# A change to a kernel

A Trainium2 kernel in raw Bass. Each change is traced through the code before it is run; then its result is given, and at the end why.

## The inputs

From the reference program:

~~~python
D_MODEL = 2048
BATCH = 1
SEQ = 256
DEPTH = 1
D_MIX = D_MODEL
D_LRU = D_MIX // 2
D_RWKV = D_MIX - D_LRU
LRU_HEADS = 8
LRU_HEAD_DIM = D_LRU // LRU_HEADS
CONV_WIDTH = 4
LRU_C = 8.0
RWKV_HEAD_DIM = 64
RWKV_HEADS = D_RWKV // RWKV_HEAD_DIM
DECAY_LORA = 64
AAA_LORA = 64
GATE_LORA = 160
RWKV_COLS = 3 * D_RWKV + DECAY_LORA + AAA_LORA + GATE_LORA
IN_COLS = 2 * D_LRU + RWKV_COLS
PEER_HEADS = 8
PEER_NKEYS = 128
PEER_EXPERTS = PEER_NKEYS * PEER_NKEYS
PEER_DQ = 256
PEER_DHALF = PEER_DQ // 2
PEER_TOPK = 16
PEER_BLOCK = 128
NORM_EPS = 1e-6
GN_EPS = 64e-5
kernel_name = "hybrid_rglru_rwkv7_peer"
~~~

The reference program's inputs, by name, type and shape:

~~~text
x: float32 [1, 256, 2048]
norm1_g: float32 [1, 2048]
w_in: float32 [1, 2048, 5408]
conv_w: float32 [1, 4, 1024]
conv_b: float32 [1, 1024]
lru_wa: float32 [1, 8, 128, 128]
lru_ba: float32 [1, 1024]
lru_wi: float32 [1, 8, 128, 128]
lru_bi: float32 [1, 1024]
lru_lambda: float32 [1, 1024]
rwkv_mu: float32 [1, 3360]
rwkv_w0: float32 [1, 1024]
rwkv_w2: float32 [1, 64, 1024]
rwkv_a0: float32 [1, 1024]
rwkv_a2: float32 [1, 64, 1024]
rwkv_g2: float32 [1, 160, 1024]
rwkv_k_k: float32 [1, 1024]
rwkv_k_a: float32 [1, 1024]
rwkv_r_k: float32 [1, 16, 64]
rwkv_lnx_w: float32 [1, 1024]
rwkv_lnx_b: float32 [1, 1024]
w_out: float32 [1, 2048, 2048]
norm2_g: float32 [1, 2048]
peer_wq: float32 [1, 2048, 2048]
peer_keys: float32 [1, 8, 2, 128, 128]
peer_u: float32 [1, 16384, 2048]
peer_v: float32 [1, 16384, 2048]
normf_g: float32 [2048]
~~~

## The kernel

This version passes the check below. Parts that the changes do not touch are left out, as marked.

~~~python
from contextlib import ExitStack
import numpy as np
import concourse.bass as bass
from concourse import mybir
F32 = mybir.dt.float32
F32R = mybir.dt.float32r
U32 = mybir.dt.uint32
BF16 = mybir.dt.bfloat16
ALU = mybir.AluOpType
ACT = mybir.ActivationFunctionType
AX_X = mybir.AxisListType.X
P = 128
SEQ = 256
NT2 = SEQ // P
D = 2048
KC = D // P
PIECE = 1024
D_LRU = 1024
CT = D_LRU // P
# ... lines 20 to 22 left out
NKEY = 128
HEADS = 8
TOPK = 16
NR = 5
# ... lines 27 to 30 left out
COLS = {}
# ... lines 32 to 37 left out
NCOL = _at
# ... lines 39 to 49 left out
N_Q = KC
N_U = NKEY
N_V = NKEY
T_OUT = N_IN
T_Q = T_OUT + N_OUT
# ... lines 55 to 63 stand in the diff
RWKV_JOBS = ["zw", "za", "gate", "ss", "kb", "bsum", "vt", "bt", "kt",
             "m1_0", "m2_0", "m1_2", "m2_2", "m3_0", "m1_1", "m2_1", "m1_3", "m2_3", "m3_1"]
for _lv in range(1, 6):
    RWKV_JOBS += [f"y{_lv}_0", f"y{_lv}_1"]
    for _half in range(2):
        RWKV_JOBS += [f"{_kind}{_lv}_{_half}" for _kind in (("t", "tt") if _lv < 5 else ("tt",))]
# ... lines 70 to 72 left out
def psum_plan():
# ... lines 74 to 77 left out
    for g in range(GROUPS):
        for t in MARKS[g]:
            names.append(("tile", t, t % 2))
        for job in RWKV_JOBS:
            names.append((job, g, 2 + ring % 6))
            ring += 1
    for c in range(CT):
        for kind in ("lr", "li"):
            names.append((kind, c, 2 + ring % 6))
# ... lines 87 to 89 left out
    for t in range(N_Q):
        names.append(("tile", T_Q + t, (T_Q + t) % 2))
        names.append(("sub", t, 2 + t % 4))
    for t in range(N_U):
# ... lines 94 to 101 stand in the diff
        plan[name, i] = (bank, uses[bank])
        uses[bank] += 1
    return plan
PLAN = psum_plan()
def full_counts():
    counts, out = [0] * 8, {}
    for (name, i), (bank, _) in PLAN.items():
        if name not in ("tile", "out", "peer"):
# ... lines 110 to 112 left out
FULLS = full_counts()
def hybrid_layer_kernel(nc, a, out):
    ctx = ExitStack()
    with ctx:
        sems = {}
        def sem(name):
            if name not in sems:
                sems[name] = ctx.enter_context(nc.semaphore(name))
            return sems[name]
        base = [16512]
        def at(name, shape, dt, offset):
            return nc.alloc_sbuf_tensor_at(name, shape, dt, offset=offset)
        def place(name, shape, dt=F32):
            size = 4 * int(np.prod(shape[1:]))
            t = at(name, shape, dt, base[0])
            base[0] += (size + 31) // 32 * 32
            return t
        raw_at = base[0]
        raw = [place(f"raw{i}", [P, PIECE]) for i in range(NR)]
        lo = [at(f"lo{i}", [P, PIECE], F32R, raw_at + 4 * PIECE * i) for i in range(NR)]
        hi = [place(f"hi{i}", [P, PIECE], F32R) for i in range(NR)]
# ... lines 134 to 139 stand in the diff
        scal = place("scal", [P, 64])
# ... lines 141 to 146 stand in the diff
        end = ARENA + 4 * ARENA_F
        identb = at("identb", [P, P], BF16, end)
        assert end + 256 <= nc.sbuf_usable_end, (end, nc.sbuf_usable_end)
        def ar(name, first, shape, dt=F32):
            assert first + int(np.prod(shape[1:])) <= ARENA_F, name
            return at(name, shape, dt, ARENA + 4 * first)
        actg = ar("actg", 0, [P, NKEY, SEQ])
        f = [0]
        def nx(name, shape, dt=F32):
            t = ar(name, f[0], shape, dt)
            f[0] += int(np.prod(shape[1:]))
# ... lines 158 to 204 left out
        x_sb = ar("x_sb", group_at, [P, NT2, D])
        h0 = ar("h0", group_at + 4096, [P, NT2, D])
        h_tmp = ar("h_tmp", group_at + 8192, [P, 2, 512])
        yL_hi = ar("yL_hi", group_at, [P, CT, SEQ], F32R)
        yL_lo = ar("yL_lo", group_at + 2048, [P, CT, SEQ], F32R)
        lr = ar("lr", group_at + 4096, [P, CT, SEQ])
        li = ar("li", group_at + 6144, [P, CT, SEQ])
        la = ar("la", group_at + 8192, [P, CT, SEQ])
        lt = ar("lt", group_at + 10240, [P, CT, SEQ])
        x2 = ar("x2", 0, [P, NT2, D])
# ... lines 215 to 221 stand in the diff
        tk_cand2 = ar("tk_cand2", TK + 896, [P, TOPK * TOPK])
        tk_sv = ar("tk_sv", TK + 1152, [P, 2, TOPK])
        tk_si = ar("tk_si", TK + 1184, [P, 2, TOPK], U32)
        tk_pos = ar("tk_pos", TK + 1216, [P, TOPK], U32)
        tk_ab = ar("tk_ab", TK + 1232, [P, 2, TOPK], U32)
        sif = ar("sif", TK + 1280, [P, NT2, 2, HEADS, TOPK])
        abf = ar("abf", TK + 1792, [P, NT2, 2, HEADS, TOPK])
        best = ar("best", TK + 2304, [P, NT2, HEADS, TOPK])
        sel = ar("sel", TK + 2560, [P, NT2, 3, HEADS * TOPK])
# ... lines 231 to 240 stand in the diff
        ps = ctx.enter_context(nc.psum_tensor("ps", [P, 8, 512], F32))
        x2_dram = nc.dram_tensor("x2_spill", (P, NT2 * D), F32, kind="Internal").ap()
        full = [sem(f"bank_full{i}") for i in range(8)]
        free = [sem(f"bank_free{i}") for i in range(8)]
        raw_in = [sem(f"raw_in{i}") for i in range(NR)]
        hi_done, lo_done, mm_done = sem("hi_done"), sem("lo_done"), sem("mm_done")
        block = ctx.enter_context(nc.Block())
        def col(name, i=0, n=1):
            first = COLS[name][0] + i
            return cols[:, first:first + n]
# ... lines 251 to 257 left out
        def bank(name, i):
            return ps[:, PLAN[name, i][0]]
        def freed(name, i):
            return free[PLAN[name, i][0]]
        def wait_full(eng, name, i):
            b, n = PLAN[name, i]
            if name == "tile":
                eng.wait_ge(mm_done, 2 * i + 2)
            else:
                eng.wait_ge(full[b], FULLS[name, i])
        def wait_free(eng, name, i):
            b, n = PLAN[name, i]
            if n:
                eng.wait_ge(free[b], n)
# ... lines 272 to 277 stand in the diff
                return lora[:, c]
            return rkv[(c // 2) % 2][:, "rkv".index(kind), c % 2]
        @block.sync
        def _(sync):
# ... lines 282 to 285 left out
            sync.dma_start(iota[:, :], a["consts"][:, P:2 * P]).then_inc(sem("iota_in"), 16)
            def load(n, src):
                if n >= NR:
                    sync.wait_ge(mm_done, n - NR + 1)
                sync.dma_start(raw[n % NR][:, :], src).then_inc(raw_in[n % NR], 16)
# ... lines 291 to 306 left out
            for c in range(N_OUT):
                ch = (c + CT) % KC
                for half in range(2):
                    load(2 * (T_OUT + c) + half,
                         a["w_out"][ch * P:(ch + 1) * P, half * PIECE:(half + 1) * PIECE])
# ... lines 312 to 314 left out
            for t in range(N_Q):
                for half in range(2):
                    load(2 * (T_Q + t) + half, a["wq"][t, half])
                if t == 0:
                    sync.wait_ge(sem("x2_done"), 8)
# ... lines 320 to 345 stand in the diff
            outv = out.rearrange("o (t p) d -> p (o t) d", p=P)
            for t in range(NT2):
                sync.wait_ge(sem("y_done"), t + 1)
                sync.dma_start(outv[:, t], xr[:, t]).then_inc(sem("out_sent"), 16)
            sync.wait_ge(sem("out_sent"), 16 * NT2)
        @block.scalar
        def _(act):
# ... lines 353 to 362 stand in the diff
                nc.scalar.activation(sd, ssq, ACT.Sqrt, scale=1.0 / D, bias=eps_c).then_inc(
                    sem("sd_done"), 1)
            def turned_hi(name, tmp):
                for j in range(8):
                    act.wait_ge(sem(f"{name}_tmp"), j + 1)
                    nc.scalar.activation(hT_hi[:, 2 * j:2 * j + 2, :].rearrange("p c t -> p (c t)"),
                                         tmp[:, j % 2], ACT.Copy).then_inc(sem(f"{name}_hi"), 1)
# ... lines 370 to 376 left out
            def result(t):
# ... lines 378 to 380 left out
                if kind == "xb":
                    if c:
                        act.wait_ge(sem("conv_done"), c)
                    nc.scalar.activation(xpad[:, 3:3 + SEQ], pb, ACT.Copy).then_inc(freed("tile", t), 1)
                elif kind == "gate":
                    nc.scalar.activation(gate[:, c], pb, ACT.Copy).then_inc(freed("tile", t), 1)
# ... lines 387 to 407 left out
            for g in range(GROUPS):
# ... lines 409 to 427 left out
                nc.scalar.activation(gT[:, :, :].rearrange("p c t -> p (c t)"), bank("gate", g),
                                     ACT.Copy).then_inc(freed("gate", g), 1)
# ... lines 430 to 442 left out
                for name, dst in (("vt", Vt), ("bt", Bt), ("kt", Kt)):
                    wait_full(act, name, g)
                    nc.scalar.activation(dst[:, :, :, :].rearrange("p c k t -> p (c k t)"),
                                         bank(name, g), ACT.Copy).then_inc(freed(name, g), 1)
                m()
                for lv in range(1, 6):
                    for half in range(2):
                        for name, dst in (("t", Tm), ("tt", TT)):
# ... lines 451 to 454 left out
                            nc.scalar.activation(
                                dst[:, 4 * half:4 * half + 4].rearrange("p a b -> p (a b)"),
                                bank(job, g), ACT.Copy).then_inc(freed(job, g), 1)
                m()
                for c in range(4):
# ... lines 460 to 462 left out
                    nc.scalar.activation(Rm[rows, :, :].rearrange("p a b -> p (a b)"),
                                         bank(f"r{c}", g)[rows, 0:256], ACT.Copy).then_inc(
# ... lines 465 to 470 left out
                nc.scalar.activation(yR_hi[:, 2 * g:2 * g + 2, :], yT[:, :, :], ACT.Copy).then_inc(
# ... lines 472 to 498 left out
            nc.scalar.activation(yL_hi[:, :, :], lt[:, :, :], ACT.Copy).then_inc(sem("yL_hi"), 1)
# ... lines 500 to 503 left out
            def scores_out(t):
                wait_full(act, "sub", t)
                nc.scalar.activation(sub[:, :, t, :], bank("sub", t)[:, 0:2 * P].rearrange(
                    "p (a b) -> p a b", a=2), ACT.Copy).then_inc(freed("sub", t), 1)
            for t in range(N_Q):
                hi_piece(2 * (T_Q + t) + 2)
                hi_piece(2 * (T_Q + t) + 3)
                if t >= 2:
                    scores_out(t - 2)
                wait_full(act, "tile", T_Q + t)
                nc.scalar.activation(qT[t % 2][:, :], bank("tile", T_Q + t)[:, 0:SEQ], ACT.Copy).then_inc(
                    freed("tile", T_Q + t), 1)
# ... lines 516 to 526 stand in the diff
                    actg[:, bass.ds(it * NR + b, 1), :].rearrange("p a b -> p (a b)"),
# ... lines 528 to 536 stand in the diff
                u_body(it)
            act.wait_ge(sem("best_sub"), 1)
            nc.scalar.activation(best[:, :, :, :], best[:, :, :, :], ACT.Exp).then_inc(
                sem("best_exp"), 1)
            with act.Fori(U_EXP // NR, U_FIRST // NR) as it:
                u_body(it)
            for i in range(3):
                wait_full(act, "idx", i)
                nc.scalar.activation(idxT[:, i], bank("idx", i)[:, 0:SEQ], ACT.Copy).then_inc(
                    freed("idx", i), 1)
            with act.Fori(U_FIRST // NR, N_U // NR) as it:
# ... lines 548 to 566 stand in the diff
                                     bias=eps_c).then_inc(sem("sd_done"), 1)
        @block.vector
        def _(dve):
            chain = [0]
            V = nc.vector
            def link(ins):
                chain[0] += 1
                ins.then_inc(sem("dve_chain"), 1)
                dve.wait_ge(sem("dve_chain"), chain[0])
            def mark(ins, name, value):
                ins.then_inc(sem(name), 1)
                dve.wait_ge(sem(name), value)
# ... lines 579 to 586 stand in the diff
                return V.tensor_scalar(o, i, s1, s2, op0, op1) if op1 is not None else \
                    V.tensor_scalar(o, i, s1, None, op0)
            def stt(o, i0, s, i1, op0, op1):
                return V.scalar_tensor_tensor(out=o, in0=i0, scalar=s, in1=i1, op0=op0, op1=op1)
            def normalise(i, x, h):
                for t in range(NT2):
                    mark(V.tensor_tensor_reduce(out=h[:, t], in0=x[:, t], in1=x[:, t], scale=1.0,
                                                scalar=0.0, op0=ALU.mult, op1=ALU.add,
# ... lines 595 to 597 left out
                for t in range(NT2):
                    link(ts(h[:, t], x[:, t], rs[:, t:t + 1], None, ALU.mult))
                dve.sem_inc(sem("rows_done"), 1)
            def turned_lo(i, name, job, tmp, gain):
                for j in range(9):
# ... lines 603 to 608 left out
                    if j:
# ... lines 610 to 612 left out
                        V.tensor_tensor(hT_lo[:, 2 * q:2 * q + 2, :].rearrange("p c t -> p (c t)"),
                                        tmp[:, q % 2], hT_hi[:, 2 * q:2 * q + 2, :].bitcast(F32).rearrange(
                                            "p c t -> p (c t)"), ALU.subtract).then_inc(freed(job, q), 1)
                        wait_read(dve, job, q)
                dve.sem_inc(sem("hT_done"), 1)
# ... lines 618 to 684 left out
            for g in range(GROUPS):
# ... lines 686 to 745 left out
                for half in range(2):
# ... lines 747 to 753 left out
                    wait_full(dve, f"m3_{half}", g)
# ... lines 755 to 801 left out
                dve.sem_inc(sem("y_rows_done"), 1)
# ... lines 803 to 815 left out
            wait_read(dve, "lr", CT - 1)
            mark(ts(lr[:, :, :], lr[:, :, :], 0.5, 0.5, ALU.mult, ALU.add), "lr_sig", 1)
            wait_read(dve, "li", CT - 1)
# ... lines 819 to 840 left out
            dve.wait_ge(mm_done, 2 * T_Q)
            for i in range(8):
                xs = x2[:, i // 4, (i % 4) * 512:(i % 4 + 1) * 512]
                V.tensor_tensor(xs, xs, bank("out", i), ALU.add).then_inc(freed("out", i), 1)
                wait_read(dve, "out", i)
                dve.sem_inc(sem("x2_done"), 1)
# ... lines 847 to 856 left out
            def head_steps(h, t):
                steps = []
                for p in range(2):
                    steps += top16(tk_sv[:, p], tk_si[:, p], sub[:, t, 2 * h + p, :], tk_s[:, :])
                def sums():
                    link(V.tensor_copy(sif[:, t, :, h, :], tk_si[:, :, :]))
                    link(V.tensor_tensor(
                        tk_cand[:, :, :], tk_sv[:, 0].unsqueeze(2).broadcast_to([P, TOPK, TOPK]),
                        tk_sv[:, 1].unsqueeze(1).broadcast_to([P, TOPK, TOPK]), ALU.add))
                def places():
                    link(ts(tk_ab[:, 0], tk_pos[:, :], 4, None, ALU.logical_shift_right))
                    link(ts(tk_ab[:, 1], tk_pos[:, :], 15, None, ALU.bitwise_and))
                    link(V.tensor_copy(abf[:, t, :, h, :], tk_ab[:, :, :]))
                steps.append(sums)
                steps += top16(best[:, t, h], tk_pos, tk_cand[:, :, :].rearrange("p a b -> p (a b)"),
# ... lines 872 to 889 stand in the diff
                steps.append(lambda t=t: link(V.tensor_tensor(
                    best[:, t], best[:, t], sm[:, t].unsqueeze(2).broadcast_to([P, HEADS, TOPK]),
                    ALU.subtract)))
            steps.append(lambda: dve.sem_inc(sem("best_sub"), 1))
            for t in range(NT2):
                for p in range(2):
                    def one_hot(t=t, p=p):
                        link(V.tensor_tensor(
                            oneh[:, :, :],
                            abf[:, t, p].rearrange("p h k -> p (h k)").unsqueeze(2).broadcast_to(
                                [P, HEADS * TOPK, TOPK]),
# ... lines 901 to 907 left out
                    def total(t=t, p=p):
                        link(V.tensor_reduce(sel[:, t, p], oneh[:, :, :], AX_X, ALU.add))
                    steps += [one_hot, keys, total]
            def softmax():
                dve.wait_ge(sem("best_exp"), 1)
                for t in range(NT2):
                    link(V.tensor_reduce(sm[:, t], best[:, t], AX_X, ALU.add))
                    link(V.reciprocal(sm[:, t], sm[:, t]))
                    link(V.tensor_tensor(
                        sel[:, t, 2].rearrange("p (h k) -> p h k", h=HEADS), best[:, t],
# ... lines 918 to 993 stand in the diff
                dve.wait_ge(sem("ssq_done"), 4 + t + 1)
            for t in range(NT2):
# ... lines 996 to 1000 left out
        def _(pe):
            def mm(o, lhsT, rhs, start, stop):
                return nc.tensor.matmul(o, lhsT, rhs, start=start, stop=stop, skip_group_check=True)
            def project(n, o):
                half = n % 2
                for k in range(8):
                    kc = 8 * half + k
                    wh, wl = (w[n % NR][:, k * P:(k + 1) * P] for w in (hi, lo))
                    mm(o, wh, hT_hi[:, kc], half == 0 and k == 0, False)
                    mm(o, wh, hT_lo[:, kc], False, False)
                    ins = mm(o, wl, hT_hi[:, kc], False, half == 1 and k == 7)
                ins.then_inc(mm_done, 1)
            def tile(t):
                wait_free(pe, "tile", t)
# ... lines 1015 to 1028 stand in the diff
                    wait_free(pe, job, j)
                    for c in range(2):
                        for t in range(NT2):
# ... lines 1032 to 1035 left out
                    ins.then_inc(full[PLAN[job, j][0]], 1)
# ... lines 1037 to 1046 left out
            for g in range(GROUPS):
# ... lines 1048 to 1054 left out
                def done(ins, name):
                    ins.then_inc(full[PLAN[name, g][0]], 1)
# ... lines 1057 to 1110 left out
                def scores(name, hl, src):
                    hp, c = slice(64 * (hl % 2), 64 * (hl % 2) + 64), hl // 2
                    o = job(name)
                    for t in range(NT2):
                        tok = slice(t * P, (t + 1) * P)
# ... lines 1116 to 1118 left out
                for par in range(2):
# ... lines 1120 to 1124 left out
                    for c in range(2):
                        for t in range(NT2):
                            tok = slice(t * P, (t + 1) * P)
# ... lines 1128 to 1133 left out
                for lv in range(1, 6):
                    for half in range(2):
                        o = job(f"y{lv}_{half}")
                        if lv > 1:
                            wait_read(pe, f"t{lv - 1}_{half}", g)
# ... lines 1139 to 1143 left out
                    for half in range(2):
                        wait_read(pe, f"y{lv}_{half}", g)
                        if lv > 1:
                            wait_read(pe, f"tt{lv - 1}_{half}", g)
# ... lines 1148 to 1162 left out
                for c in range(4):
                    rows, t = slice(64 * (c % 2), 64 * (c % 2) + 64), c // 2
                    tok = slice(t * P, (t + 1) * P)
# ... lines 1166 to 1212 left out
            pe.wait_ge(sem("conv_done"), CT)
            for c in range(CT):
                for q, name in enumerate(("lr", "li")):
                    wait_free(pe, name, c)
                    mm(bank(name, c)[:, 0:SEQ], wai[:, q, c], xc[:, c], True, True).then_inc(
                        full[PLAN[name, c][0]], 1)
# ... lines 1219 to 1221 left out
            for c in range(N_OUT):
                yh, yl = (yR_hi, yR_lo) if c < CT else (yL_hi, yL_lo)
                if c == CT:
                    pe.wait_ge(sem("yL_lo"), 1)
# ... lines 1226 to 1232 stand in the diff
            pe.wait_ge(sem("hT_done"), 2)
            pe.wait_ge(sem("keys_in"), 16)
            def key_scores(t):
                wait_free(pe, "sub", t)
                wait_read(pe, "tile", T_Q + t)
                for tt in range(NT2):
                    ins = mm(bank("sub", t)[:, tt * P:(tt + 1) * P], qT[t % 2][:, tt * P:(tt + 1) * P],
                             keysT[:, t], tt == 0, tt == 1)
                ins.then_inc(full[PLAN["sub", t][0]], 1)
            for t in range(N_Q):
                tile(T_Q + t)
# ... lines 1244 to 1257 stand in the diff
                for t in range(NT2):
# ... lines 1259 to 1289 stand in the diff
    same = (t // CHUNK) == (s // CHUNK)
    def pairs(lv):
        return ((t >> (lv + 1)) == (s >> (lv + 1))) & ((t >> lv) % 2 == 1) & ((s >> lv) % 2 == 0)
# ... lines 1293 to 1295 left out
    assert len(masks) == N_MASK
    reset = np.ones((P, 8, 65))
    reset[:, :, 0] = 0
    parts = [eye, np.broadcast_to(s, (P, P))] + masks + [reset.reshape(P, -1)]
# ... lines 1300 to 1309 left out
def kernel(**inputs):
# ... lines 1311 to 1317 left out
    for t, (kind, c) in enumerate(ORDER):
        first = starts[kind] + c * P
# ... lines 1320 to 1329 left out
        "peer_u": _tiles(i["peer_u"][0].T), "peer_v": i["peer_v"][0].reshape(NKEY, NKEY, D),
# ... lines 1331 to 1347 left out
~~~

## The check

Each version is built for the chip and then run in the instruction-level simulator with its race detector on. The run must end, and the outputs must be finite and agree with the reference within bounds. A version can fail by a data race, a semaphore race, a deadlock, NaN or inf, wrong values, a read of memory that it has not written, or a refusal by the build. The simulator fills memory that was never written with NaN and refuses most reads of bytes that still belong to an earlier tile. The race detector takes semaphore waits and drains, with what follows from them, as order. Queue order serves between TensorE's matmuls and transposes, except in the row-tile case below; on another engine it does not order a compute instruction's write after an earlier compute instruction's read, whatever the distance. It also counts as data races, when nothing orders them, two engines on one PSUM bank and 32-partition quadrant, reads included; two matmuls from different row tiles of one tiling mode into one bank and quadrant; and two Pool instructions in which different Q7 cores both read or both write the same 16 partitions, the cores being counted from each operand's start partition. A wait on an engine's compute instruction covers its earlier compute instructions. Most reads of SBUF or PSUM bytes last written under another tensor's name are refused, padding included.

## Change 1, to the kernel above

~~~diff
--- before.py
+++ after.py
@@ -55,9 +55,14 @@
 T_U = T_Q + N_Q
 T_V = T_U + N_U
 N_MASK = 11
-N_G = SEQ // 4
-U_FIRST = 95
-U_EXP = 75
+TOPK_TILE = 95
+U_EXP = 50
+U_FIRST = 65
+I_EARLY = 64
+N_LATE = NKEY - I_EARLY
+N_G2 = SEQ // 2
+N_G4 = SEQ // 4
+LATE_BANK = {-1: 5, 0: 4, 1: 5, 2: 6, 3: 7, 4: 5}
 SHIFTED = [t for t, (kind, _) in enumerate(ORDER) if kind in ("lora", "r", "k", "v")]
 MU = {t: {"r": 0, "k": CT, "v": 2 * CT, "lora": 3 * CT}[ORDER[t][0]] + ORDER[t][1] for t in SHIFTED}
 MARKS = [range(9, 18), range(18, 27), range(27, 36), range(36, N_IN)]
@@ -94,8 +99,6 @@
         names.append(("tile", T_U + t, t % NR))
     for i in range(3):
         names.append(("idx", i, NR + i))
-    for i in range(SEQ // 4):
-        names.append(("gm", i, 2 + i % 4))
     names += [("peer", i, i) for i in range(8)]
     uses, plan = [0] * 8, {}
     for name, i, bank in names:
@@ -134,6 +137,7 @@
         hT_at = base[0]
         hT_hi = place("hT_hi", [P, KC, SEQ], F32R)
         hT_lo = place("hT_lo", [P, KC, SEQ], F32R)
+        cols_at = base[0]
         cols = place("cols", [P, NCOL])
         ident = place("ident", [P, P])
         iota = place("iota", [P, P])
@@ -141,6 +145,7 @@
         idx_at = base[0]
         idxT = place("idxT", [P, 3, SEQ])
         xpad = at("xpad", [P, SEQ + 3], F32, idx_at + 1024)
+        mshift_at = base[0]
         mshift = [place(f"mshift{i}", [P, 1 + SEQ]) for i in range(2)]
         ARENA = (base[0] + 31) // 32 * 32
         ARENA_F = 32768
@@ -215,7 +220,7 @@
         h2 = ar("h2", 4096, [P, NT2, D])
         h2_tmp = ar("h2_tmp", 8192, [P, 2, 512])
         keysT = ar("keysT", 20480, [P, 2 * HEADS, NKEY])
-        TK = U_FIRST * SEQ
+        TK = TOPK_TILE * SEQ
         qT = [ar(f"qT{i}", TK + i * SEQ, [P, SEQ]) for i in range(2)]
         tk_s = ar("tk_s", TK + 512, [P, P])
         tk_cand = ar("tk_cand", TK + 640, [P, TOPK, TOPK])
@@ -231,10 +236,14 @@
         sm = ar("sm", TK + 3328, [P, NT2, HEADS])
         sub = ar("sub", TK + 4096, [P, NT2, 2 * HEADS, P])
         oneh = ar("oneh", TK + 4096, [P, HEADS * TOPK, TOPK])
-        oneB = [at(f"oneB{i}", [P, 4, P], F32, hT_at + 2048 * i) for i in range(2)]
-        oneA = [at(f"oneA{i}", [P, 4, P], F32, hT_at + 4096 + 2048 * i) for i in range(2)]
-        a_hi = [at(f"a_hi{i}", [P, SEQ], F32R, hT_at + 8192 + 1024 * i) for i in range(NR)]
-        a_lo = [at(f"a_lo{i}", [P, SEQ], F32R, hT_at + 13312 + 1024 * i) for i in range(NR)]
+        assert 4 * NCOL >= 512 and nc.sbuf_usable_end - end >= 512
+        oneB = [at(f"oneB{i}", [P, 2, P], F32, mshift_at + 1024 * i) for i in range(2)]
+        oneA = [at(f"oneA{i}", [P, 2, I_EARLY], F32, o) for i, o in enumerate((cols_at, end))]
+        oneB4 = [at(f"oneB4_{i}", [P, 4, P], F32, hT_at + 2048 * i) for i in range(3)]
+        oneA4 = [at(f"oneA4_{i}", [P, 4, NKEY - I_EARLY], F32, hT_at + 6144 + 1024 * i)
+                 for i in range(3)]
+        a_hi = [at(f"a_hi{i}", [P, SEQ], F32R, hT_at + 9216 + 1024 * i) for i in range(NR)]
+        a_lo = [at(f"a_lo{i}", [P, SEQ], F32R, hT_at + 14336 + 1024 * i) for i in range(NR)]
         xr = ar("xr", 0, [P, NT2, D])
         gf = ar("gf", 4096, [P, D])
         junk = ar("junk", 6144, [P, D])
@@ -272,6 +281,10 @@
         def wait_read(eng, name, i):
             b, n = PLAN[name, i]
             eng.wait_ge(free[b], n + 1)
+        def wait_raw(eng, n, it=0, step=2 * NR):
+            eng.wait_ge(raw_in[n % NR], it * (16 * step // NR) + 16 * (n // NR + 1))
+        def wait_slot(eng, n, it=0, step=2 * NR):
+            eng.wait_ge(mm_done, it * step + (n - NR + 1))
         def dest(t):
             kind, c = ORDER[t]
             if kind == "lora":
@@ -320,26 +333,32 @@
                     sync.dma_start(keysT[:, :, :], a["keys"]).then_inc(sem("keys_in"), 16)
                     sync.dma_start(x2_dram, x2[:, :, :].rearrange("p t d -> p (t d)")).then_inc(
                         sem("x2_out"), 16)
+            def load_in_loop(n, src, it, step):
+                wait_slot(sync, n, it, step)
+                sync.dma_start(raw[n % NR][:, :], src).then_inc(raw_in[n % NR], 16)
             def u_load(it, tiles=NR):
                 for q in range(2 * tiles):
-                    n = 2 * T_U + q
-                    sync.wait_ge(mm_done, it * (2 * NR) + (n - NR + 1))
-                    sync.dma_start(raw[n % NR][:, :], a["peer_u"][it * NR + q // 2, q % 2]).then_inc(
-                        raw_in[n % NR], 16)
-            def v_load(it, tiles=NR):
-                for q in range(2 * tiles):
-                    n = 2 * T_V + q
-                    sync.wait_ge(mm_done, it * (2 * NR) + (n - NR + 1))
-                    sync.dma_start(raw[n % NR][:, :], a["peer_v"][
-                        it * NR + q // 2, :, (q % 2) * PIECE:(q % 2 + 1) * PIECE]).then_inc(
-                        raw_in[n % NR], 16)
+                    load_in_loop(2 * T_U + q, a["peer_u"][it * NR + q // 2, q % 2], it, 2 * NR)
+            def v_row(i, half):
+                return a["peer_v"][i, :, half * PIECE:(half + 1) * PIECE]
             with sync.Fori(0, N_U // NR) as it:
                 u_load(it)
             u_load(N_U // NR, N_U % NR)
-            with sync.Fori(0, N_V // NR) as it:
-                v_load(it)
-            v_load(N_V // NR, N_V % NR)
-            sync.wait_ge(sem("alo_done"), N_V)
+            for half in range(2):
+                first = 2 * T_V + half * I_EARLY
+                with sync.Fori(0, I_EARLY // NR) as it:
+                    for b in range(NR):
+                        load_in_loop(first + b, v_row(it * NR + b, half), it, NR)
+                for i in range(I_EARLY // NR * NR, I_EARLY):
+                    load(first + i, v_row(i, half))
+            first = 2 * (T_V + I_EARLY)
+            with sync.Fori(0, N_LATE // NR) as it:
+                for q in range(2 * NR):
+                    load_in_loop(first + q, v_row(it * NR + (I_EARLY + q // 2), q % 2), it, 2 * NR)
+            for i in range(N_LATE // NR * NR, N_LATE):
+                for half in range(2):
+                    load(first + 2 * i + half, v_row(I_EARLY + i, half))
+            sync.wait_ge(sem("alo_done"), I_EARLY + N_V)
             sync.wait_ge(sem("x2_out"), 16)
             sync.dma_start(xr[:, :, :].rearrange("p t d -> p (t d)"), x2_dram).then_inc(sem("xr_in"), 16)
             sync.dma_start(gf[:, :], a["normf_g"].partition_broadcast(P)).then_inc(sem("gf_in"), 16)
@@ -353,10 +372,10 @@
             def mark(ins, name, value):
                 ins.then_inc(sem(name), 1)
                 act.wait_ge(sem(name), value)
-            def hi_piece(n):
-                act.wait_ge(raw_in[n % NR], 16 * (n // NR + 1))
+            def hi_piece(n, it=0, step=2 * NR):
+                wait_raw(act, n, it, step)
                 if n >= NR:
-                    act.wait_ge(mm_done, n - NR + 1)
+                    wait_slot(act, n, it, step)
                 nc.scalar.activation(hi[n % NR][:, :], raw[n % NR][:, :], ACT.Copy).then_inc(hi_done, 1)
             def norm_root(i):
                 act.wait_ge(sem("ssq_done"), 2 * i + 2)
@@ -516,11 +535,6 @@
             scores_out(N_Q - 2)
             scores_out(N_Q - 1)
             act.wait_ge(sem("x2_out"), 16)
-            def u_hi(it, q):
-                n = 2 * T_U + q
-                act.wait_ge(raw_in[n % NR], it * 32 + 16 * (n // NR + 1))
-                act.wait_ge(mm_done, it * (2 * NR) + (n - NR + 1))
-                nc.scalar.activation(hi[n % NR][:, :], raw[n % NR][:, :], ACT.Copy).then_inc(hi_done, 1)
             def u_gelu(it, b):
                 act.wait_ge(mm_done, it * (2 * NR) + 2 * (T_U + b + 1))
                 nc.scalar.activation(
@@ -528,9 +542,9 @@
                     ps[:, b % NR, 0:SEQ], ACT.Gelu_apprx_tanh).then_inc(free[b % NR], 1)
             def u_body(it, first=False, tiles=NR):
                 for b in range(tiles):
+                    hi_piece(2 * (T_U + b) + 2, it)
+                    hi_piece(2 * (T_U + b) + 3, it)
                     if not (first and b == 0):
-                        u_hi(it, 2 * b)
-                        u_hi(it, 2 * b + 1)
                         u_gelu(it, b - 1)
             u_body(0, True)
             with act.Fori(1, U_EXP // NR) as it:
@@ -548,19 +562,32 @@
                 u_body(it)
             u_body(N_U // NR, tiles=N_U % NR)
             u_gelu(N_U // NR, N_U % NR - 1)
-            act.wait_ge(sem("gated"), N_G)
-            def v_body(it, tiles=NR):
-                for b in range(tiles):
-                    nc.scalar.activation(a_hi[b][:, :], actg[:, bass.ds(it * NR + b, 1), :].rearrange(
-                        "p a b -> p (a b)"), ACT.Copy).then_inc(sem("ahi_done"), 1)
-                    for n in (2 * (T_V + b), 2 * (T_V + b) + 1):
-                        act.wait_ge(raw_in[n % NR], it * 32 + 16 * (n // NR + 1))
-                        act.wait_ge(mm_done, it * (2 * NR) + (n - NR + 1))
-                        nc.scalar.activation(hi[n % NR][:, :], raw[n % NR][:, :],
-                                             ACT.Copy).then_inc(hi_done, 1)
-            with act.Fori(0, N_V // NR) as it:
-                v_body(it)
-            v_body(N_V // NR, N_V % NR)
+            def act_hi(k, i, it=0):
+                nc.scalar.activation(a_hi[k % NR][:, :], actg[:, bass.ds(it * NR + i, 1), :].rearrange(
+                    "p a b -> p (a b)"), ACT.Copy).then_inc(sem("ahi_done"), 1)
+            act.wait_ge(sem("gates_used"), N_G2)
+            act_hi(0, 0)
+            for half in range(2):
+                first, k = 2 * T_V + half * I_EARLY, half * I_EARLY
+                with act.Fori(0, I_EARLY // NR) as it:
+                    for b in range(NR):
+                        hi_piece(first + b + 2, it, NR)
+                        act_hi(k + b + 1, b + 1, it)
+                for i in range(I_EARLY // NR * NR, I_EARLY):
+                    hi_piece(first + i + 2)
+                    if half == 1 and i == I_EARLY - 1:
+                        act.wait_ge(sem("gates_used"), N_G2 + N_G4)
+                    act_hi(k + i + 1, 0 if half == 0 and i == I_EARLY - 1 else i + 1)
+            first, k = 2 * (T_V + I_EARLY), 2 * I_EARLY
+            with act.Fori(0, N_LATE // NR) as it:
+                for b in range(NR):
+                    hi_piece(first + 2 * b + 2, it)
+                    hi_piece(first + 2 * b + 3, it)
+                    act_hi(k + b + 1, I_EARLY + b + 1, it)
+            for i in range(N_LATE // NR * NR, N_LATE - 1):
+                hi_piece(first + 2 * i + 2)
+                hi_piece(first + 2 * i + 3)
+                act_hi(k + i + 1, I_EARLY + i + 1)
             for t in range(NT2):
                 act.wait_ge(sem("ssq_done"), 4 + t + 1)
                 nc.scalar.activation(sd[:, t:t + 1], ssq[:, t:t + 1], ACT.Sqrt, scale=1.0 / D,
@@ -579,8 +606,8 @@
             def out_of(ins, name, i):
                 ins.then_inc(freed(name, i), 1)
                 wait_read(dve, name, i)
-            def lo_piece(n):
-                dve.wait_ge(hi_done, n + 1)
+            def lo_piece(n, it=0, step=2 * NR):
+                dve.wait_ge(hi_done, it * step + (n + 1))
                 V.tensor_tensor(lo[n % NR][:, :], raw[n % NR][:, :], hi[n % NR][:, :].bitcast(F32),
                                 ALU.subtract).then_inc(lo_done, 1)
             def ts(o, i, s1, s2, op0, op1=None):
@@ -872,18 +899,16 @@
                                tk_cand2[:, :])
                 steps.append(places)
                 return steps
-            for t in range(NT2):
-                for h in range(HEADS):
-                    if h == 0 and t == 0:
-                        for i in range(4):
-                            wait_read(dve, "sub", N_Q - 4 + i)
-                    for q, step in enumerate(head_steps(h, t)):
-                        lo_piece(2 * T_U + 2 + 8 * (t * HEADS + h) + q)
-                        step()
-            def subtract_max():
-                V.tensor_tensor(best[:, :, :, :], best[:, :, :, :],
-                                best_max.broadcast_to([P, NT2, HEADS, TOPK]),
-                                ALU.subtract).then_inc(sem("best_sub"), 1)
+            for i in range(4):
+                wait_read(dve, "sub", N_Q - 4 + i)
+            steps = [step for t in range(NT2) for h in range(HEADS) for step in head_steps(h, t)]
+            piece = 2 * T_U + 2
+            while steps:
+                lo_piece(piece)
+                for _ in range(1 + piece % 2):
+                    if steps:
+                        steps.pop(0)()
+                piece += 1
             steps = []
             for t in range(NT2):
                 steps.append(lambda t=t: link(V.tensor_copy(sm[:, t], best[:, t, :, 0])))
@@ -918,76 +943,107 @@
                         sm[:, t].unsqueeze(2).broadcast_to([P, HEADS, TOPK]), ALU.mult))
                 dve.sem_inc(sem("sel_done"), 1)
             dve.wait_ge(sem("iota_in"), 16)
-            first = 2 * T_U + 2 + 128
-            last = 2 * (T_U + U_FIRST)
-            for q in range(last - first):
-                lo_piece(first + q)
-                if q % 3 == 0 and q // 3 < len(steps):
-                    steps[q // 3]()
-                if q == last - first - 6:
+            last = 2 * (T_U + U_FIRST) + 2
+            while steps:
+                lo_piece(piece)
+                if piece % 2:
+                    steps.pop(0)()
+                piece += 1
+            assert U_EXP <= piece // 2 - T_U + 2 and piece + 4 <= last, (piece // 2 - T_U, last)
+            for n in range(piece, last):
+                if n == last - 4:
                     softmax()
-            assert (last - first - 6) // 3 >= len(steps)
-            def u_body(it, tiles=NR):
-                for n in range(2 * T_U, 2 * (T_U + tiles)):
-                    dve.wait_ge(hi_done, it * (2 * NR) + (n + 1))
-                    V.tensor_tensor(lo[n % NR][:, :], raw[n % NR][:, :], hi[n % NR][:, :].bitcast(F32),
-                                    ALU.subtract).then_inc(lo_done, 1)
-            with dve.Fori(U_FIRST // NR, N_U // NR) as it:
-                u_body(it)
-            u_body(N_U // NR, N_U % NR)
+                lo_piece(n)
+            def onehots(m, tok, count, bufB, bufA, first_i):
+                V.tensor_tensor(bufB[:, :, :],
+                                idxT[:, 1, bass.ds(tok, count)].unsqueeze(2).broadcast_to([P, count, P]),
+                                iota[:, :].unsqueeze(1).broadcast_to([P, count, P]), ALU.is_equal)
+                for k in range(count):
+                    ins = V.tensor_scalar(bufA[:, k], iota[:, first_i:first_i + 64],
+                                          idxT[:, 0, bass.ds(tok + k, 1)],
+                                          idxT[:, 2, bass.ds(tok + k, 1)], ALU.is_equal, ALU.mult)
+                ins.then_inc(sem("onehots_made"), 1)
+            def gated(m, tok, count, b, first_i):
+                dve.wait_ge(sem("gates_made"), m + 1)
+                v = actg[:, first_i:first_i + 64, bass.ds(tok, count)].rearrange("p i t -> p t i")
+                V.tensor_tensor(v, v, ps[:, b, 0:64 * count].rearrange("p (t i) -> p t i", t=count),
+                                ALU.mult).then_inc(sem("gates_used"), 1)
             for i in range(3):
                 wait_read(dve, "idx", i)
+            wait_read(dve, "tile", T_U + I_EARLY - 1)
+            def early_onehots(it, r):
+                m = it * (2 * NR) + (r - 2 * U_FIRST)
+                if not (isinstance(it, int) and m < 2):
+                    dve.wait_ge(sem("gates_made"), it * (2 * NR) + (r - 2 * U_FIRST - 1))
+                onehots(m, it * (4 * NR) + (2 * r - 4 * U_FIRST), 2, oneB[r % 2], oneA[r % 2], 0)
+            def early_gated(it, r):
+                gated(it * (2 * NR) + (r - 2 * U_FIRST), it * (4 * NR) + (2 * r - 4 * U_FIRST), 2,
+                      5 + r % 2, 0)
+            def u_body(it, first=False, tiles=NR):
+                for r in range(2 * tiles):
+                    early_onehots(it, r)
+                    lo_piece(2 * T_U + r + 2, it)
+                    if not (first and r == 0):
+                        early_gated(it, r - 1)
+            u_body(U_FIRST // NR, True)
+            with dve.Fori(U_FIRST // NR + 1, N_U // NR) as it:
+                u_body(it)
+            u_body(N_U // NR, tiles=N_U % NR)
+            for r in range(2 * (N_U % NR), 2 * (N_U % NR) + 2):
+                early_onehots(N_U // NR, r)
+                early_gated(N_U // NR, r - 1)
+            early_gated(N_U // NR, r)
             for t in range(T_V - NR, T_V):
                 wait_read(dve, "tile", t)
-            def one_a(it, q):
-                b2, n2 = PLAN["gm", (q - 2) % 4]
-                dve.wait_ge(full[b2], it + (FULLS["gm", (q - 2) % 4] - (1 if q < 2 else 0)))
-                for k in range(4):
-                    tok = it * 16 + (4 * q + k)
-                    V.tensor_scalar(oneB[q % 2][:, k], iota[:, :], idxT[:, 1, bass.ds(tok, 1)], None,
-                                    ALU.is_equal)
-                    ins = V.tensor_scalar(oneA[q % 2][:, k], iota[:, :], idxT[:, 0, bass.ds(tok, 1)],
-                                          idxT[:, 2, bass.ds(tok, 1)], ALU.is_equal, ALU.mult)
-                ins.then_inc(sem("onehots_made"), 1)
-            def gated(it, q):
-                b, n = PLAN["gm", q % 4]
-                dve.wait_ge(full[b], it + (FULLS["gm", q % 4] - (1 if q < 0 else 0)))
-                v = actg[:, :, bass.ds(it * 16 + 4 * q, 4)].rearrange("p i t -> p t i")
-                V.tensor_tensor(v, v, ps[:, b].rearrange("p (t i) -> p t i", t=4),
-                                ALU.mult).then_inc(free[b], 1)
-            def g_body(it, first=False):
-                for q in range(4):
-                    one_a(it, q)
-                    if not (first and q == 0):
-                        gated(it, q - 1)
-            g_body(0, True)
-            with dve.Fori(1, N_G // 4) as it:
-                g_body(it)
-            gated(N_G // 4, -1)
-            for b in range(4):
-                wait_read(dve, "gm", N_G - 4 + b)
-            dve.sem_inc(sem("gated"), N_G)
-            def v_body(it, tiles=NR):
-                for b in range(tiles):
-                    dve.wait_ge(sem("ahi_done"), it * NR + (b + 1))
-                    V.tensor_tensor(a_lo[b][:, :], actg[:, bass.ds(it * NR + b, 1), :].rearrange(
-                        "p a b -> p (a b)"), a_hi[b][:, :].bitcast(F32), ALU.subtract).then_inc(
-                        sem("alo_done"), 1)
-                    for n in (2 * (T_V + b), 2 * (T_V + b) + 1):
-                        dve.wait_ge(hi_done, it * (2 * NR) + (n + 1))
-                        V.tensor_tensor(lo[n % NR][:, :], raw[n % NR][:, :],
-                                        hi[n % NR][:, :].bitcast(F32), ALU.subtract).then_inc(
-                            lo_done, 1)
-            with dve.Fori(0, N_V // NR) as it:
-                v_body(it)
-            v_body(N_V // NR, N_V % NR)
+            dve.wait_ge(sem("gates_used"), N_G2)
+            def act_lo(k, i, it=0):
+                dve.wait_ge(sem("ahi_done"), it * NR + (k + 1))
+                V.tensor_tensor(a_lo[k % NR][:, :], actg[:, bass.ds(it * NR + i, 1), :].rearrange(
+                    "p a b -> p (a b)"), a_hi[k % NR][:, :].bitcast(F32), ALU.subtract).then_inc(
+                    sem("alo_done"), 1)
+            def late_onehots(it, b):
+                if not (isinstance(it, int) and it * NR + b < 2):
+                    dve.wait_ge(sem("gates_made"), it * NR + (N_G2 + b - 1))
+                onehots(0, it * (4 * NR) + 4 * b, 4, oneB4[b % 3], oneA4[b % 3], I_EARLY)
+            def late_gated(it, b):
+                gated(it * NR + (N_G2 + b), it * (4 * NR) + 4 * b, 4, LATE_BANK[b], I_EARLY)
+            def early_v(it, b, half, prev=True, next_i=None):
+                if half == 0:
+                    late_onehots(it, b)
+                lo_piece(2 * T_V + half * I_EARLY + b + 2, it, NR)
+                if half == 0 and prev:
+                    late_gated(it, b - 1)
+                act_lo(half * I_EARLY + b + 1, b + 1 if next_i is None else next_i, it)
+            act_lo(0, 0)
+            for half in range(2):
+                for b in range(NR):
+                    early_v(0, b, half, prev=b > 0)
+                with dve.Fori(1, I_EARLY // NR) as it:
+                    for b in range(NR):
+                        early_v(it, b, half)
+                for b in range(I_EARLY % NR):
+                    at_end = half == 0 and b == I_EARLY % NR - 1
+                    early_v(I_EARLY // NR, b, half,
+                            next_i=-(I_EARLY // NR) * NR if at_end else None)
+                if half == 0:
+                    late_gated(I_EARLY // NR, I_EARLY % NR - 1)
+            first, k = 2 * (T_V + I_EARLY), 2 * I_EARLY
+            with dve.Fori(0, N_LATE // NR) as it:
+                for b in range(NR):
+                    lo_piece(first + 2 * b + 2, it)
+                    lo_piece(first + 2 * b + 3, it)
+                    act_lo(k + b + 1, I_EARLY + b + 1, it)
+            for i in range(N_LATE // NR * NR, N_LATE - 1):
+                lo_piece(first + 2 * i + 2)
+                lo_piece(first + 2 * i + 3)
+                act_lo(k + i + 1, I_EARLY + i + 1)
             dve.wait_ge(sem("xr_in"), 16)
             dve.wait_ge(sem("gf_in"), 16)
             dve.wait_ge(mm_done, 2 * (T_V + N_V))
             for t in range(NT2):
                 for j in range(4):
                     xs = xr[:, t, j * 512:(j + 1) * 512]
-                    link(V.tensor_tensor(xs, xs, bank("peer", 4 * t + j), ALU.add))
+                    link(V.tensor_tensor(xs, xs, bank("peer", 4 * (j // 2) + 2 * t + j % 2), ALU.add))
                 V.tensor_tensor_reduce(out=junk[:, :], in0=xr[:, t], in1=xr[:, t], scale=1.0,
                                        scalar=0.0, op0=ALU.mult, op1=ALU.add,
                                        accum_out=ssq[:, t:t + 1]).then_inc(sem("ssq_done"), 1)
@@ -1015,14 +1071,13 @@
                 for n in (2 * t, 2 * t + 1):
                     pe.wait_ge(lo_done, n + 1)
                     project(n, bank("tile", t)[:, 0:SEQ])
-            def rows_out(n, half, act_hi, act_lo, banks, start, stop):
+            def rows_out(n, act_hi, act_lo, banks, start, stop):
                 for t in range(NT2):
                     ah, al = (x[:, t * P:(t + 1) * P] for x in (act_hi, act_lo))
                     for w, lhsT, s, e in ((hi[n % NR], ah, start, False), (lo[n % NR], ah, False, False),
                                           (hi[n % NR], al, False, stop)):
                         for j in range(2):
-                            ins = mm(banks(4 * t + 2 * half + j), lhsT,
-                                     w[:, j * 512:(j + 1) * 512], s, e)
+                            ins = mm(banks(t, j), lhsT, w[:, j * 512:(j + 1) * 512], s, e)
                 ins.then_inc(mm_done, 1)
             def turn(job, rows):
                 for j in range(8):
@@ -1226,7 +1281,8 @@
                 for half in range(2):
                     n = 2 * (T_OUT + c) + half
                     pe.wait_ge(lo_done, n + 1)
-                    rows_out(n, half, yh[:, c % CT], yl[:, c % CT], lambda i: bank("out", i),
+                    rows_out(n, yh[:, c % CT], yl[:, c % CT],
+                             lambda t, j: bank("out", 4 * t + 2 * half + j),
                              c == 0, c == N_OUT - 1)
             pe.wait_ge(sem("rows_done"), 2)
             turn("x2", h2)
@@ -1244,14 +1300,33 @@
                 if t:
                     key_scores(t - 1)
             key_scores(N_Q - 1)
-            def u_body(it, tiles=NR):
+            def u_body(it, tiles=NR, gates=False, first=False):
                 for b in range(tiles):
                     pe.wait_ge(free[b], it + PLAN["tile", T_U + b][1])
-                    for n in (2 * (T_U + b), 2 * (T_U + b) + 1):
+                    for half in range(2):
+                        n = 2 * (T_U + b) + half
                         pe.wait_ge(lo_done, it * (2 * NR) + (n + 1))
                         project(n, ps[:, b, 0:SEQ])
-            with pe.Fori(0, U_FIRST // NR) as it:
-                u_body(it)
+                        if gates:
+                            early_gates(it, 2 * b + half)
+            def gate_products(m_made, m_used, bufB, bufA, b):
+                pe.wait_ge(sem("onehots_made"), m_made)
+                if m_used is not None:
+                    pe.wait_ge(sem("gates_used"), m_used)
+                for k in range(bufB.shape[1]):
+                    ins = mm(ps[:, b, 64 * k:64 * k + 64], bufB[:, k], bufA[:, k], k == 0,
+                             k == bufB.shape[1] - 1)
+                ins.then_inc(sem("gates_made"), 1)
+            def early_gates(it, r):
+                m = it * (2 * NR) + (r - 2 * U_FIRST)
+                early = isinstance(it, int) and m < 2
+                gate_products(it * (2 * NR) + (r - 2 * U_FIRST + 1),
+                              None if early else it * (2 * NR) + (r - 2 * U_FIRST - 1),
+                              oneB[r % 2], oneA[r % 2], 5 + r % 2)
+            def late_gates(it, b):
+                early = isinstance(it, int) and it * NR + b < 2
+                gate_products(it * NR + (N_G2 + b + 1), None if early else it * NR + (N_G2 + b - 1),
+                              oneB4[b % 3], oneA4[b % 3], LATE_BANK[b])
             pe.wait_ge(sem("sel_done"), 1)
             for i in range(3):
                 wait_free(pe, "idx", i)
@@ -1259,31 +1334,42 @@
                     ins = nc.tensor.transpose(bank("idx", i)[:, t * P:(t + 1) * P], sel[:, t, i],
                                               ident[:, :])
                 ins.then_inc(full[PLAN["idx", i][0]], 1)
-            with pe.Fori(U_FIRST // NR, N_U // NR) as it:
-                u_body(it)
-            u_body(N_U // NR, N_U % NR)
-            with pe.Fori(0, N_G // 4) as it:
-                for q in range(4):
-                    b, n = PLAN["gm", q]
-                    pe.wait_ge(free[b], it + n)
-                    pe.wait_ge(sem("onehots_made"), it * 4 + (q + 1))
-                    for k in range(4):
-                        ins = mm(ps[:, b, k * P:(k + 1) * P], oneB[q % 2][:, k], oneA[q % 2][:, k],
-                                 k == 0, k == 3)
-                    ins.then_inc(full[b], 1)
+            for i in range(3):
+                wait_read(pe, "idx", i)
+            u_body(U_FIRST // NR, gates=True)
+            with pe.Fori(U_FIRST // NR + 1, N_U // NR) as it:
+                u_body(it, gates=True)
+            u_body(N_U // NR, N_U % NR, gates=True)
+            for r in range(2 * (N_U % NR), 2 * (N_U % NR) + 2):
+                early_gates(N_U // NR, r)
             for b in range(8):
                 wait_free(pe, "peer", b)
-            def v_body(it, tiles=NR, start=False, stop=False):
-                for b in range(tiles):
-                    pe.wait_ge(sem("alo_done"), it * NR + (b + 1))
-                    for n in (2 * (T_V + b), 2 * (T_V + b) + 1):
-                        pe.wait_ge(lo_done, it * (2 * NR) + (n + 1))
-                        rows_out(n, n % 2, a_hi[b], a_lo[b], lambda i: ps[:, i], start and b == 0,
-                                 stop and b == tiles - 1)
-            v_body(0, start=True)
-            with pe.Fori(1, N_V // NR) as it:
-                v_body(it)
-            v_body(N_V // NR, N_V % NR, stop=True)
+            def v_piece(n, k, half, it=0, step=2 * NR, start=False, stop=False):
+                pe.wait_ge(sem("alo_done"), it * NR + (k + 1))
+                pe.wait_ge(lo_done, it * step + (n + 1))
+                rows_out(n, a_hi[k % NR], a_lo[k % NR], lambda t, j: ps[:, 4 * half + 2 * t + j],
+                         start, stop)
+            def early_v(it, b, half, start=False):
+                v_piece(2 * T_V + half * I_EARLY + b, half * I_EARLY + b, half, it, NR, start)
+                if half == 0:
+                    late_gates(it, b)
+            for half in range(2):
+                for b in range(NR):
+                    early_v(0, b, half, start=b == 0)
+                with pe.Fori(1, I_EARLY // NR) as it:
+                    for b in range(NR):
+                        early_v(it, b, half)
+                for b in range(I_EARLY % NR):
+                    early_v(I_EARLY // NR, b, half)
+                if half == 0:
+                    pe.wait_ge(sem("gates_used"), N_G2 + N_G4)
+            first, k = 2 * (T_V + I_EARLY), 2 * I_EARLY
+            with pe.Fori(0, N_LATE // NR) as it:
+                for q in range(2 * NR):
+                    v_piece(first + q, k + q // 2, q % 2, it)
+            for i in range(N_LATE // NR * NR, N_LATE):
+                for half in range(2):
+                    v_piece(first + 2 * i + half, k + i, half, stop=i == N_LATE - 1)
 def _consts():
     t, s = np.arange(P)[:, None], np.arange(P)[None, :]
     eye = np.eye(P)
~~~

### Trace

1. The hunks in order.
 - Constants: `TOPK_TILE = 95`, `U_EXP = 50`, `U_FIRST = 65`, `I_EARLY`, `N_LATE`, `N_G2 = 128`, `N_G4 = 64`, `LATE_BANK`. The "gm" jobs leave the bank plan.
 - SBUF: `cols_at` and `mshift_at` are named. `oneB` goes over mshift, `oneA` over cols and after `end`. `oneB4`, `oneA4`, `a_hi` and `a_lo` go over hT. `TK` now uses `TOPK_TILE`.
 - Helpers `wait_raw` and `wait_slot` (semaphores `raw_in`, `mm_done`).
 - sync: `u_load` is rewritten, and V loads run as half 0 and half 1 of 64 rows, then 64 late rows.
 - ACT: `hi_piece` takes `it` and `step`, `u_body` runs two pieces ahead, and the V phase is three loops with `act_hi`.
 - DVE: `lo_piece` takes `it`, the top-k steps are repacked against pieces, gates are made during U and early V, and the V phase is rewritten.
 - Final add: the peer bank index is permuted.
 - PE: `rows_out` signature, `u_body` with `gates`, `gate_products`, the call sequence around `sel_done`, and V as `v_piece`.

2. Overlays. mshift tensors take 1028 bytes, rounded to 1056, so 2112 in all; `oneB` uses 2048. In hT: `oneB4` 0..6144, `oneA4` to 9216, `a_hi` to 14336, `a_lo` to 19456, within 32768. `act_hi(0, 0)` follows `act.wait_ge(sem("gates_used"), N_G2)`. Gate product 128 on PE comes after the last U projection, so hT is dead by then. Whether `eps_c` lies in the first 128 columns of `cols` is in lines left out.

3. `TK = 95 * 256 = 24320` keeps its former value. Tile 95 of `actg` is the first to overwrite the top-k area. The ACT copies of `idx` stand before `Fori(U_FIRST // NR, ...)`, that is before tile 65's body, so `sel` has been read before tile 95. This closes.

4. `wait_raw` with step 10 gives `it * 32 + 16 * (n // 5 + 1)`. Ten pieces per trip put two loads in each slot, 32 counts. With step 5 it gives 16 per trip, one load. Both agree. `wait_slot` gives `it * step + n - 4`, the completion of piece n-5. These are sound provided PE raises `mm_done` for every piece.

5. ACT run-ahead. The Q loop ends with `hi_piece(2 * (T_Q + 15) + 3)` = piece 2T_U+1. `u_body(0, True)` starts at 2T_U+2. Tile 127 ends at 2T_U+257 = 2T_V+1, and the V loops start at `first + b + 2` = 2T_V+2. Contiguous.

6. Does the DVE step schedule need more hi pieces than ACT gives before `best_sub`? The old loop used exactly eight pieces per head, so 16 heads give 128 steps. Even pieces take one step and odd pieces two. Pieces 2T_U+2 to 2T_U+85 (84 pieces) take 126 steps and the next two take the rest. `piece` is then 2T_U+88.
 The second list has 4 softmax preparations, `best_sub` and 12 selection steps, 17 in all, one per odd piece. `best_sub` follows piece 2T_U+97, and the last step follows 2T_U+121. ACT before `best_sub` has made pieces up to 2T_U+2*49+3 = 2T_U+101. So this order alone has no cycle. The assert gives 50 <= 63 and 126 <= 132.

7. `softmax()` is called at n = 2T_U+128. It waits for `best_exp`, which ACT issues after tile 49's body. Then `sel_done` is raised. So `sel_done` needs lo pieces up to 2T_U+127 first, which need hi pieces to the same number, which need `mm_done` near 2T_U+123.

8. Who raises `mm_done` over the first 65 U tiles? On PE the old sequence was `with pe.Fori(0, U_FIRST // NR) as it:` / `u_body(it)`, then `pe.wait_ge(sem("sel_done"), 1)`. The diff removes both lines of that loop. In their place stand the definitions `gate_products`, `early_gates` and `late_gates`, and the next executed line is the `sel_done` wait.
 After it come the six transposes, `wait_read(pe, "idx", i)`, `u_body(U_FIRST // NR, gates=True)` (trip 13), `Fori(U_FIRST // NR + 1, ...)` and trip 25. Is a replacement loop over 0..13 elsewhere? The hunk runs without a gap from `key_scores(N_Q - 1)` to `sel_done`, and no call stands there. Trips 0 to 12 are never issued by PE.

9. The values by hand. After Q tile 15, `mm_done` = 2T_U, and PE stops at `sel_done`. ACT in `u_body(0, True)`:
 - b=0: `hi_piece(2T_U+2)` waits for `mm_done >= 2T_U-2` and `hi_piece(2T_U+3)` for 2T_U-1, both met; the gelu is skipped.
 - b=1: `hi_piece(2T_U+4)` waits for 2T_U, met. `hi_piece(2T_U+5)` waits for 2T_U+1, which never comes.
 `hi_done` stops at 2T_U+5.

10. DVE: `lo_piece(2T_U+4)` waits for `hi_done >= 2T_U+5`, met. `lo_piece(2T_U+5)` waits for 2T_U+6, never met. Only 4 of the 128 head steps have run (1 at piece 2, 2 at piece 3, 1 at piece 4), so `sel_done` is out of reach. sync stands in `u_load(0)` at q=5, waiting for `mm_done >= 2T_U+1`. The cycle is PE on `sel_done` from DVE, DVE on `hi_done` from ACT, ACT on `mm_done` from PE.

11. Could another increment break it? `mm_done` rises only in `project` and `rows_out`, both on PE. `sel_done` rises only in `softmax`, and `hi_done` only in the ACT hi pieces. None escapes.

12. Remaining places, briefly. Late gates use banks 4, 5, 6, 7, 5 while half 0 of V writes banks 0 to 3. Before half 1 writes banks 4 to 7, PE waits for `gates_used >= 192`. The wrapped row is `next_i = -60` with `it = 12`, so 60 - 60 = row 0. The peer index `4 * (j // 2) + 2 * t + j % 2` matches `4 * half + 2 * t + j`. `is_equal` with pointer scalars is the form used before. The early gates on banks 5 and 6 follow the idx reads through `wait_read(pe, "idx", i)`. None of these points to an earlier failure.

13. Weighing. The missing PE loop gives a three-engine wait cycle on every schedule, reached at the start of the U phase, before any new one-hot or gate buffer is touched. The unseen placement of `eps_c` could matter only at the end, which would not be reached. No new operand looks refused by the build. The forecast is a hang, with PE at `sel_done`.

Verdict before the run: it deadlocks (chance of passing: 2 in 100).

### Result

The version deadlocked.

~~~text
DeadlockException: Deadlock detected!
simulate(): machine quiescent with 10 timeline(s) still parked — deadlock:
  Core 0: SP waits for PE, PE waits for DVE, DVE waits for ACT, ACT waits for SP.
  The program has branches, so an instruction said to be still to come may never run.
  Core 0: SP is stuck at I-13528 (FusedRegOps, just before kernel.py:338): mm_done (Sem123) is 150 and must be >= 151. PE I-11852 (Matmult, kernel.py:1059) would add 1, but comes 32 instructions after I-11815, where PE is stuck; 71 more instructions would add to it.
  Core 0: PE is stuck at I-11815 (EventSemaphore, just before kernel.py:1334): sel_done (Sem192) is 0 and must be >= 1. DVE I-5208 (EventSemaphore, just before kernel.py:611) would add 1, but comes 555 instructions after I-4296, where DVE is stuck.
  Core 0: DVE is stuck at I-4296 (TensorTensor, kernel.py:611): hi_done (Sem121) is 155 and must be >= 156. ACT I-1926 (Activation, kernel.py:379) would add 1, but comes 1 instruction after I-1925, where ACT is stuck; 76 more instructions would add to it.
  Core 0: ACT is stuck at I-1925 (EventSemaphore, just before kernel.py:379): raw_in0 (Sem116) is 496 and must be >
~~~

## Trying a fix

Step 8 found it: PE parks at `sel_done` 0, leaving SP's `mm_done` at 150 and DVE's `hi_done` at 155. ACT's cut line shows `raw_in0` at 496, so its link runs through SP. Trips 0 to 12 belong just before that wait.

~~~diff
--- before.py
+++ after.py
@@ -1328,4 +1328,6 @@
                 gate_products(it * NR + (N_G2 + b + 1), None if early else it * NR + (N_G2 + b - 1),
                               oneB4[b % 3], oneA4[b % 3], LATE_BANK[b])
+            with pe.Fori(0, U_FIRST // NR) as it:
+                u_body(it)
             pe.wait_ge(sem("sel_done"), 1)
             for i in range(3):
~~~

PE now issues 130 U pieces before `sel_done`. They need `lo` through 2T_U+129; ACT prepares pieces through 2T_U+131 before the idx copies, and DVE calls `softmax` at 2T_U+128, so no cycle remains there. Trip 13 then continues with gates. Later counts close at 128 early gates, 192 gates in all and 192 `alo_done`. The overlays on `cols` and `identb` run for the first time; the left-out placement of `eps_c` is the main risk. Chance of passing: 88 in 100.

The patched version passed the check.

The run confirms that the two lines cure the deadlock and that the later gates, V loops and buffer overlays also pass; the patched version was not run on a chip. The patch brings in only the waits that `u_body` already holds, on `free` and `lo_done`, and gives up no part of the change, since tiles 0 to 64 were to be projected without gates anyway. The printed code shows no other place with the same slip.

## Why change 1 failed

A wait can end only if the increments that it needs can be issued without first passing that wait, on its own engine or through the waits of others. The rule follows from the code's semaphores. Before the change, PE's loop over the first U tiles stood ahead of the `sel_done` wait and kept the other engines supplied; without it `mm_done` stays at 150 while PE waits. A chip should hang on the same waits (inferred, not run). The Trainium skill's "Debugging Trainium Hangs" names unsatisfiable semaphore waits as a usual cause.

The trace in hindsight. The forecast of a hang was right. Step 8 decided it, and step 10's values for sync and DVE agree with the message.

Step 9 is false in "`hi_piece(2T_U+5)` waits for 2T_U+1": ACT stops earlier in that call, at `wait_raw`. Step 10 repeats this in "ACT on `mm_done` from PE": ACT waits for SP, and SP waits for PE, so the cycle has four engines. Step 13's "three-engine wait cycle" is wrong in the same way.

Step 2 left the placement of `eps_c` open because of left-out lines. The patched version, which keeps these overlays, passed in the simulator. The trace named no second fault, and the run showed none.

To carry over. When a diff rewrites an engine's stream and turns loop bodies into helper definitions, check that the work of each removed loop is still issued, as far as any wait or result needs it. Then trace each later wait back to the increments which that loop made.
